# A change to a kernel

A Trainium2 kernel in raw Bass. Each change is traced through the code before it is run; then its result is given, and at the end why.

## The inputs

From the reference program:

~~~python
D_MODEL = 1024
BATCH = 1
SEQ = 1024
DEPTH = 1
DEC_BATCH = 8
DEC_SEQ = 4
PAST_LEN = 2048
PAGE_SIZE = 128
M_HEADS = 4
M_HEAD_DIM = D_MODEL // 8
D_A = M_HEADS * M_HEAD_DIM
CONV_W = 4
M_CHUNK = 128
N_HEADS = 8
HEAD_DIM = D_MODEL // 16
D_B = N_HEADS * HEAD_DIM
KV_GROUPS = 2
HEADS_PER_GROUP = N_HEADS // KV_GROUPS
KV_W = KV_GROUPS * HEAD_DIM
CMP_STRIDE = 16
CMP_BLOCK = 2 * CMP_STRIDE
SLC_BLOCK = 64
N_SELECT = 16
WINDOW = 512
Q_BLOCK = 128
D_FF = -(-8 * D_MODEL // (3 * 256)) * 256
RMS_EPS = 1e-6
NEG = -1e30
BIG = 1e30
SIZES = (2 * D_A, D_A, D_A, M_HEADS, M_HEADS, D_B, KV_W, KV_W, KV_W, KV_W, KV_W, KV_W, 3 * N_HEADS, 2 * D_MODEL)
SPLITS = tuple(int(s) for s in np.cumsum(SIZES)[:-1])
D_IN = sum(SIZES)
kernel_name = "hybrid_mlstm_nsa_decoder_step"
~~~

The reference program's inputs, by name, type and shape:

~~~text
x_prompt: float32 [1, 1024, 1024]
x_sample: float32 [8, 4, 1024]
cache_k_cmp: float32 [1, 160, 128, 2, 64]
cache_v_cmp: float32 [1, 160, 128, 2, 64]
cache_k_slc: float32 [1, 160, 128, 2, 64]
cache_v_slc: float32 [1, 160, 128, 2, 64]
state_k_win: float32 [1, 8, 512, 2, 64]
state_v_win: float32 [1, 8, 512, 2, 64]
state_conv: float32 [1, 8, 3, 1024]
state_C: float32 [1, 8, 4, 128, 128]
state_n: float32 [1, 8, 4, 128]
state_m: float32 [1, 8, 4]
page_table: int32 [8, 16]
norm_mix: float32 [1, 1024]
w_in: float32 [1, 1024, 5408]
b_in: float32 [1, 5408]
conv_w: float32 [1, 4, 1024]
conv_b: float32 [1, 1024]
cmp_pos_k: float32 [1, 32, 64]
cmp_pos_v: float32 [1, 32, 64]
cmp_proj_k: float32 [1, 64, 64]
cmp_proj_v: float32 [1, 64, 64]
m_norm: float32 [1, 512]
w_a: float32 [1, 512, 1024]
w_b: float32 [1, 512, 1024]
w_o: float32 [1, 1024, 1024]
norm_ffn: float32 [1, 1024]
w_ffn_in: float32 [1, 1024, 5632]
w_ffn_out: float32 [1, 2816, 1024]
norm_final: float32 [1024]
~~~

## The kernel

This version passes the check below. Parts that the changes do not touch are left out, as marked.

~~~python
import math
from contextlib import ExitStack
import numpy as np
import concourse.bass as bass
from concourse import mybir
F32 = mybir.dt.float32
I32 = mybir.dt.int32
F32R = mybir.dt.float32r
U32 = mybir.dt.uint32
ALU = mybir.AluOpType
ACT = mybir.ActivationFunctionType
AX = mybir.AxisListType
P = 128
DM = 1024
KD = DM // P
SEQ = 1024
NB, NT = 8, 4
NS_TOK = NB * NT
TOK = SEQ + NS_TOK
QT = SEQ // P
# ... lines 21 to 26 left out
HG = NH // NG
# ... lines 28 to 43 left out
C_AQ, C_KV, C_G, C_MRG = 2056, 2568, 3336, 3360
# ... lines 45 to 51 left out
    def __init__(self, eng, sem, start=0):
        self.eng, self.sem, self.n = eng, sem, start
# ... lines 54 to 223 left out
        self.s_u, self.s_lf, self.s_f, self.s_m, self.s_arg, self.s_ws, self.s_reset = [
            tile(f"sample_{n}", [MH, NS_TOK]) for n in ("u", "lf", "F", "m", "arg", "ws", "reset")]
# ... lines 226 to 388 left out
def stage_project(k):
    nc, ps = k.nc, k.ps
    KB, NRAW, NSPLIT, LEAD = 4, 2, 3, 2
    PER = KD // KB
# ... lines 393 to 396 left out
    NBK = NJ * PER
# ... lines 398 to 412 left out
    w_h = [k.at(f"fm_w_h{i}", off + 2 * i * KB * 512, [P, KB, P], F32R) for i in range(NSPLIT)]
    w_l = [k.at(f"fm_w_l{i}", off + (2 * i + 1) * KB * 512, [P, KB, P], F32R) for i in range(NSPLIT)]
# ... lines 415 to 440 left out
    s_h, s_h_act = k.sem("h_ready_dve"), k.sem("h_ready_act")
# ... lines 442 to 444 left out
    s_wh, s_wl, s_used = k.sem("fm_w_h"), k.sem("fm_w_l"), k.sem("fm_block_used")
# ... lines 446 to 454 left out
    def w_cols(j, kt):
        w_in = k.w_in[0].rearrange("(k p) n -> p k n", p=P)[:, kt:kt + KB]
# ... lines 457 to 481 left out
    with nc.Block() as block:
        @block.sync
        def _(sp):
# ... lines 485 to 517 left out
            for n in range(NRAW, NBK):
                load(n)
                j, late = n // PER - 4, n % PER == 0
# ... lines 521 to 549 left out
        def _(pool):
# ... lines 551 to 563 left out
            def split(n):
                pool.wait_ge(s_wh, n + 1)
                pool.tensor_tensor(w_l[n % NSPLIT][:], raw[n % NRAW][:], w_h[n % NSPLIT][:].bitcast(F32), ALU.subtract)\
                    .then_inc(s_wl, 1)
# ... lines 568 to 579 left out
        def _(act):
# ... lines 581 to 607 left out
            def root(lot):
                a, b = X_LOTS[lot]
                act.wait_ge(s_mean, lot + 1)
                act.activation(k.rstd_x[:, a:b], k.rstd_x[:, a:b], ACT.Sqrt).then_inc(s_root, 1)
# ... lines 612 to 626 left out
            def split(n):
                if n >= NBK:
                    return
                act.wait_ge(s_raw[n % NRAW], full_at[n])
                if n >= NSPLIT:
                    act.wait_ge(s_used, n - NSPLIT + 1)
                act.copy(w_h[n % NSPLIT][:], raw[n % NRAW][:]).then_inc(s_wh, 1)
# ... lines 634 to 642 left out
            def evac(j):
# ... lines 644 to 661 left out
                elif kind == "q":
# ... lines 663 to 665 left out
                    ins = act.activation(chunks(k.aq[:, i, :]), src, ACT.Identity, bias=k.cols[:, b:b + 1],
                                         scale=k.q_scale[:, i:i + 1])
# ... lines 668 to 837 left out
        def _(pe):
# ... lines 839 to 883 left out
            for n in range(NBK):
# ... lines 885 to 891 left out
                for kt in range(KB):
# ... lines 893 to 896 left out
                    if kt == KB - 1:
                        mm.then_inc(s_used, 1)
# ... lines 899 to 919 left out
def stage_mlstm(k):
    nc, ps = k.nc, k.ps
    V1 = MD + 1
    def first_queries(pool):
# ... lines 924 to 930 left out
        pool.tensor_tensor(k.q_l0[0][0:HD], src[0:HD], k.q_hh[0][0:HD].bitcast(F32), ALU.subtract).then_inc(s_q0, 1)
# ... lines 932 to 957 left out
    block_of, ws_b = work("in_sample", [NS_TOK, NB]), work("ws_by_sample", [NS_TOK, NB, MH])
    assert off <= k.TOP
    k.Q_OFF = k.CMP_END + 2 * HG * (SEQ + k.LW + HD) * 4
# ... lines 961 to 982 left out
    n_c, n_n, s_zero = k.sem("C_loaded"), k.sem("n_loaded"), k.sem("mlstm_zeroed")
# ... lines 984 to 986 left out
    s_num, s_dc, s_c, s_var, s_root = (k.sem("num_product"), k.sem("dC_product"), k.sem("C_updated"),
# ... lines 988 to 997 stand in the diff
        return (P if c < S else NS_TOK), slice(c * P, min((c + 1) * P, TOK))
# ... lines 999 to 1005 left out
    with nc.Block() as block:
# ... lines 1007 to 1016 left out
        def _(pool):
            pool.memset(C_p[:], 0.0).then_inc(s_zero, 1)
            pool.memset(block_of[:], 1.0).then_inc(s_zero, 1)
            pool.wait_ge(s_zero, 2)
            pool.affine_select(out=block_of[:], in_=block_of[:], compare_op=ALU.is_ge, fill=0.0, base=0,
                               pattern=[[-NT, NB]], channel_multiplier=1).then_inc(s_zero, 1)
            pool.wait_ge(s_zero, 3)
            pool.affine_select(out=block_of[:], in_=block_of[:], compare_op=ALU.is_ge, fill=0.0, base=NT - 1,
                               pattern=[[NT, NB]], channel_multiplier=-1).then_inc(s_zero, 1)
# ... lines 1026 to 1057 left out
            for c in range(S):
                pool.wait_ge(s_exp, MH * (c + 1))
                if c == 4:
                    pool.wait_ge(s_num, 3)
                    pool.wait_ge(s_qi, 3)
                    pool.memset(q_b, 0.0).then_inc(s_zero, 1)
# ... lines 1064 to 1078 left out
        def _(pe):
            pe.wait_ge(n_n, 16)
            pe.transpose(ps[:, DC, 0:NB * MH], n_in[:], k.ident[0:NB * MH, 0:NB * MH]).then_inc(s_nt, 1)
            def ahead(c):
# ... lines 1083 to 1100 left out
                for h in range(MH):
                    mm = pe.matmul(heads(ST, n)[0:n, h], k.qk[:, MH + h, t], k.qk[:, h, t], start=True, stop=True)
# ... lines 1103 to 1105 left out
                for h in range(MH):
                    mm = pe.transpose(ps[0:n, KT, h * P:(h + 1) * P], k.qk[:, MH + h, t], k.ident[:])
# ... lines 1108 to 1114 stand in the diff
            ahead(0)
            for c in range(S + 1):
# ... lines 1117 to 1121 left out
                if c >= BACK:
                    turn_out(c - BACK, DC + 1)
# ... lines 1124 to 1127 left out
                if c == 0:
                    pe.wait_ge(s_zero, 1)
# ... lines 1130 to 1141 left out
                if c >= BACK:
                    pe.wait_ge(s_at, c - BACK + 1)
# ... lines 1144 to 1150 left out
                else:
                    for b in range(NB):
# ... lines 1153 to 1157 left out
                                           start=True, stop=True)
                        mm.then_inc(s_dc, 1)
# ... lines 1160 to 1169 stand in the diff
            pe.transpose(ps[0:NB * MH + MH, KT, 0:P], n_cols[:], k.ident[:]).then_inc(s_nt, 1)
        @block.scalar
        def _(act):
            def exponentials(c):
# ... lines 1174 to 1177 left out
                for h in range(MH):
                    act.activation(weight[0:n, h, 0:n], heads(BCM, n)[0:n, h], ACT.Exp,
                                   bias=k.gate_cols[0:n, c, 0, h:h + 1]).then_inc(s_exp, 1)
            def weighted_keys(c):
# ... lines 1182 to 1184 left out
                for h in range(MH):
                    ins = act.activation(kws[c % 2][:, h, :], ps[:, KT, h * P:(h + 1) * P], ACT.Copy,
                                         scale=k.gate_cols[:, c, 3, h:h + 1])
                ins.then_inc(s_kws, 1)
            def keep(c):
                act.wait_ge(s_num, c + 1)
                for h in range(0, MH, 2):
                    ins = act.copy(num_of(c)[:, h:h + 2, :].rearrange("p h v -> p (h v)"), ps[:, NUM + h // 2, 0:2 * V1])
                ins.then_inc(s_kept, 1)
            def root(lot):
                c0, c1, n = lots[lot]
                act.wait_ge(s_var, lot + 1)
                act.activation(tmp[0:n, c0:c1, :], tmp[0:n, c0:c1, :], ACT.Sqrt).then_inc(s_root, 1)
            def normed(c):
                n, t = tokens(c)
                act.wait_ge(s_r, 1 if c < S // 2 else 2 if c < S else 3)
                for h in range(MH):
# ... lines 1202 to 1208 stand in the diff
            for c in range(S):
                if c + 1 < S:
# ... lines 1211 to 1214 left out
                if c < 3 * NG:
# ... lines 1216 to 1218 left out
                    act.copy(h, src).then_inc(s_keys_h, 1)
# ... lines 1220 to 1223 left out
            def sample_keys(b):
                if b > 1:
                    act.wait_ge(s_dc, S + b - 1)
                for h in range(MH):
                    ins = act.activation(kws[b % 2][0:NS_TOK, h, :], ps[0:NS_TOK, KT, h * P:(h + 1) * P], ACT.Copy,
                                         scale=ws_b[:, b, h:h + 1])
                ins.then_inc(s_kws, 1)
            act.wait_ge(s_kt, S + 1)
            act.wait_ge(s_ws, 1)
            act.wait_ge(s_dc, S)
            sample_keys(0)
            sample_keys(1)
# ... lines 1236 to 1244 stand in the diff
            link = Chain(dve, s_chain)
            dve.wait_ge(s_nt, 1)
            dve.tensor_copy(C_s[:, :, MD], ps[:, DC, 0:NB * MH]).then_inc(s_nt, 1)
            def scaled_queries(c):
# ... lines 1249 to 1252 left out
                else:
                    dve.wait_ge(s_zero, 5)
# ... lines 1255 to 1259 left out
            def weights(c):
                n, t = tokens(c)
                dve.wait_ge(s_st, c + 1)
                dve.wait_ge(s_mask, c + 1 if c < S else S + 2)
                dve.tensor_tensor(wt[c % 2][0:n, :, 0:n], heads(ST, n)[0:n], weight[0:n, :, 0:n], ALU.mult)\
# ... lines 1265 to 1274 stand in the diff
                for b in range(NB):
                    dve.wait_ge(s_dc, S + b + 1)
                    for h in range(MH):
                        i = b * MH + h
# ... lines 1279 to 1285 stand in the diff
                    dve.wait_ge(s_kept, c + 1)
                else:
                    dve.wait_ge(s_num, c + 1)
                for h in range(MH):
                    src = num_of(c)[:, h] if c < S else pair(NUM, h)[0:n]
# ... lines 1291 to 1317 left out
            def gated_output(c, bank):
                n, t = tokens(c)
                dve.wait_ge(s_hnt, c + 1)
                for h in range(MH):
                    ins = dve.scalar_tensor_tensor(k.aT[:, h, t], heads(bank, n)[:, h],
# ... lines 1323 to 1331 stand in the diff
                    scaled_queries(c + 1)
# ... lines 1333 to 1337 left out
                if c >= BACK:
                    gated_output(c - BACK, DC + 1)
                if 1 <= c <= 3 * NG:
                    src, h, l = key_parts(c - 1)
                    dve.wait_ge(s_keys_h, c)
                    dve.tensor_tensor(l, src, h.bitcast(F32), ALU.subtract)
# ... lines 1344 to 1349 left out
class SampleTables:
    def __init__(self, k):
# ... lines 1352 to 1364 left out
        self.before = k.at("block_before", off, [P, NBLK, NBLK])
# ... lines 1366 to 1385 left out
        at = [[k.Q_OFF + 8192 + (2 * part + kd) * 2048 for kd in range(2)]
              + [self.hole[2 + 2 * part + kd] for kd in range(2)]
              + [k.HT_OFF + 16384 + part * 8192 + kd * 2048 for kd in range(4)] for part in range(2)]
        self.h = [[k.at(f"hT_first{part}{kd}", at[part][kd], [P, 512], F32R) for kd in range(KD)] for part in range(2)]
        self.w_raw = [k.at(f"early_w_raw{i}", self.hole[6 + i], [P, 4, P]) for i in range(2)]
        self.s_h = [k.sem(f"hT_first_loaded{i}") for i in range(4)]
        self.s_wraw = [k.sem(f"early_w_raw_full{i}") for i in range(2)]
    def load_h(self, k, sp, kd):
        for part in range(2):
            sp.dma_start(self.h[part][kd][:].bitcast(F32), k.hT_copy[part, :, kd, 0:512]).then_inc(self.s_h[kd // 2], 16)
    def load_weights(self, k, sp, m):
        c, kt = C_MRG + m // 2 * P, m % 2 * 4
# ... lines 1398 to 1460 left out
def stage_nsa_prompt(k):
# ... lines 1462 to 1464 left out
    WT = LW // P
    SLEN = SEQ + LW + HD
    NS, NPT, NTB, LAG = 2 * HG, 6, 3, 3
    off = k.CMP_END
    s_buf = [k.at(f"scores{i}", off + i * SLEN * 4, [P, SLEN]) for i in range(NS)]
# ... lines 1470 to 1477 left out
    part = k.at("out_part", off, [P, HG * P])
# ... lines 1479 to 1494 left out
    factor = [k.at(f"row_factor{i}", off + 64 * i, [P, 3 * HG]) for i in range(2)]
    off += 128
    assert off <= k.ROWS_OFF
    batches = [(0, qt) for qt in range(QT)] + [(1, qt) for qt in reversed(range(QT))]
    NBAT = len(batches)
# ... lines 1500 to 1509 left out
    tiles = [(b, n, t) for b, (_, qt) in enumerate(batches) for n, t in enumerate(key_tiles(qt))]
    first_tile = [min(x for x, t in enumerate(tiles) if t[0] == b) for b in range(NBAT)] + [len(tiles)]
    def steps_at(b, n):
        count = first_tile[b + 1] - first_tile[b]
        if b + 1 == NBAT:
            return []
        return [s for s in range(2 * HG) if s * count * 3 // (8 * HG) == n]
    def factors_at(b):
        count = first_tile[b + 1] - first_tile[b]
        return max((2 * HG - 1) * count * 3 // (8 * HG) + 1, count - 4)
    k.sample = SampleTables(k)
# ... lines 1521 to 1526 stand in the diff
    s_qh, s_q, s_last = k.sem("queries_h"), k.sem("queries"), k.sem("new_keys_kept")
# ... lines 1528 to 1536 left out
    with nc.Block() as block:
# ... lines 1538 to 1550 left out
        def _(pool):
            def scale_win_cmp(b):
                m = min(batches[b][1] + 1, WT) * P
                for u in range(b * HG, (b + 1) * HG):
                    i = u % HG
                    s = s_buf[u % NS][:, SEQ:SEQ + m]
                    pool.wait_ge(s_fac, u // 2 + 1)
# ... lines 1558 to 1592 left out
        def _(pe):
            def scores_slc(u):
# ... lines 1595 to 1600 left out
                keys = (qt + 1) * P
# ... lines 1602 to 1608 left out
            def scores_win_cmp(u):
# ... lines 1610 to 1613 left out
                first, keys = max(0, qt - WT + 1) * P, (qt + 1) * P
                for a in range(0, keys - first, 512):
                    m = min(512, keys - first - a)
# ... lines 1617 to 1620 left out
                pe.matmul(ps[:, 3, P:P + HD], q_l0[b % 2][:, i, :], k.cmp_hl[g][:], start=False, stop=True)\
                  .then_inc(s_b, 1)
# ... lines 1623 to 1629 stand in the diff
                    pe.wait_ge(s_cmp, HG * (b + 1))
                if x >= NTB:
                    pe.wait_ge(s_pl, x - NTB + 1)
                for i in range(HG):
                    mm = pe.transpose(ps[0:m, 4 + x % NTB, i * P:(i + 1) * P], s_buf[(b * HG + i) % NS][:, col:col + m],
                                      k.ident[:])
                mm.then_inc(s_turn, 1)
            def pv(x):
                b, n, (branch, kt, _, m) = tiles[x]
                g, _ = batches[b]
# ... lines 1640 to 1665 left out
        def _(act):
            def exp_slc(u):
                b, i = u // HG, u % HG
                keys = (batches[b][1] + 1) * P
# ... lines 1670 to 1673 left out
            def exp_win_cmp(u):
                b, i = u // HG, u % HG
                s = s_buf[u % NS]
                act.wait_ge(s_tb, u + 1)
                for br, (a, m) in ((WINB, (SEQ, min(batches[b][1] + 1, WT) * P)), (CMP, (SEQ + LW, NCB))):
                    ins = act.activation(s[:, a:a + m], s[:, a:a + m], ACT.Exp, bias=top[:, u % NS, br:br + 1], scale=-1.0,
                                         accum_out=sums[b % 2][:, br * HG + i:br * HG + i + 1])
                ins.then_inc(s_eb, 1)
            def high_part(x):
                b, n, (_, _, _, m) = tiles[x]
                act.wait_ge(s_turn, x + 1)
                if x == 4:
                    act.wait_ge(s_vl, 3 * NG)
# ... lines 1687 to 1692 stand in the diff
                if b:
                    act.wait_ge(s_out, b)
                act.copy(part[own_rows(g), :], ps[other_rows(g), 7, :]).then_inc(s_part, 1)
            def value_high(n):
                src, h, _ = value_parts(VALUES[n])
                act.copy(h, src).then_inc(s_vh, 1)
            value_high(0)
            for u in range(HG):
                exp_slc(u)
                exp_win_cmp(u)
                if u:
# ... lines 1704 to 1709 stand in the diff
                    out_part(b - 1)
# ... lines 1711 to 1716 stand in the diff
            link = Chain(dve, s_chain)
            def room(u):
# ... lines 1719 to 1721 left out
            def biased_slc(u):
                b, h = u // HG, batches[u // HG][0] * HG + u % HG
                keys = (batches[b][1] + 1) * P
# ... lines 1725 to 1729 left out
                dve.tensor_tensor_reduce(s_buf[u % NS][:, 0:keys], two[:, 0:keys], k.dist[:, SEQ - keys:SEQ], -SLOPES[h],
                                         -3 * NEG, ALU.add, ALU.min, top[:, u % NS, 0:1]).then_inc(s_ta, 1)
            def biased_win_cmp(u):
# ... lines 1733 to 1738 left out
                dve.tensor_tensor_reduce(s[:, SEQ:SEQ + win], two[:, 0:win], k.dist[:, SEQ + LW - win:SEQ + LW], -SLOPES[h],
                                         -3 * NEG, ALU.add, ALU.min, top[:, u % NS, 1:2])
                dve.tensor_tensor_reduce(s[:, SEQ + LW:SEQ + LW + NCB], ps[:, 3, P:P + NCB],
                                         k.dist[:, SEQ + LW + 56 - 8 * qt:][:, 0:NCB], -SLOPES[h], -3 * NEG, ALU.add, ALU.min,
                                         top[:, u % NS, 2:3]).then_inc(s_tb, 1)
            def factors(u):
                b, i = u // HG, u % HG
                g, qt = batches[b]
                f = factor[b % 2][:].rearrange("p (b i) -> p i b", i=HG)[:, i - 1:i + 1, :]
                total = sums[b % 2][:].rearrange("p (b i) -> p i b", i=HG)[:, i - 1:i + 1, :]
# ... lines 1749 to 1754 stand in the diff
                ins = dve.tensor_tensor(f, f, k.gates[:, qt, g * HG + i - 1:g * HG + i + 1, :], ALU.mult)
                if qt == 0:
                    link(ins)
                    ins = dve.tensor_scalar(f[:, :, CMP:], f[:, :, CMP:], k.has_cmp[:], None, ALU.mult)
# ... lines 1759 to 1769 stand in the diff
                dve.tensor_tensor(pt_l[x % NPT][0:m, :], ps[0:m, 4 + x % NTB, :], pt_h[x % NPT][0:m, :].bitcast(F32),
                                  ALU.subtract).then_inc(s_pl, 1)
            def out_sum(b):
                g, qt = batches[b]
# ... lines 1774 to 1777 left out
            def value_low(n):
                src, h, l = value_parts(VALUES[n])
                dve.wait_ge(s_vh, n + 1)
                dve.tensor_tensor(l, src, h.bitcast(F32), ALU.subtract).then_inc(s_vl, 1)
# ... lines 1782 to 1803 left out
def stage_nsa_samples(k):
# ... lines 1805 to 1812 left out
    q_pad, new_bias, same, token_of, rel_c, before, rel = (t.q_pad, t.new_bias, t.same, t.token_of, t.rel_c, t.before,
                                                           t.rel)
# ... lines 1815 to 1817 left out
    KB, NW, NBLOCK = 4, 2, 4 * KD
    k.merge_raw = [k.at(f"merge_raw{i}", k.ROWS_OFF + i * KB * 512, [P, KB, P]) for i in range(5)]
    assert 4 * KB * 512 <= PAST * 4
    w_h = [k.at(f"early_w_h{i}", k.SPARE_OFF + i * 4096, [P, KB, P], F32R) for i in range(NW)]
    w_l = [k.at(f"early_w_l{i}", k.SPARE_OFF + i * 4096 + 2048, [P, KB, P], F32R) for i in range(NW)]
# ... lines 1823 to 1832 left out
    def between(i):
        return t.hole[i] + 2048
    kt = k.at("sample_kT", between(7), [P, PAST])
# ... lines 1836 to 1854 left out
    tops, neg_tops, sums, factor = col("s_top", 3), col("s_neg_top", 3), col("s_sum", 3), col("s_factor", 3)
    padded = col("cmp_probs_padded", 4 * (NBLK + 1))
    part, imp, rank = col("block_part", NBLK), col("importance", NBLK), col("block_rank", NBLK)
# ... lines 1858 to 1861 left out
    assert 2 * NBLK * NBLK * 4 + 64 <= NTILE * P * 4
    s_chain, s_zero = k.sem("s_chain"), k.sem("s_zeroed")
    s_wraw, s_ha = t.s_wraw, t.s_h
# ... lines 1865 to 1868 left out
    s_turn, s_scores, s_cmp_scores = k.sem("s_k_turned"), k.sem("s_scores_done"), k.sem("s_cmp_scores")
    s_ev = [k.sem("s_turn_evac_act"), k.sem("s_turn_evac_dve")]
    s_tables = k.sem("s_tables_ready")
    s_neg, s_exp, s_pb, s_ranked = k.sem("s_neg_ready"), k.sem("s_exps"), k.sem("s_blocks_ready"), k.sem("s_ranked")
# ... lines 1873 to 1878 stand in the diff
              + [(SNEW, NS_TOK), (WNEW, NS_TOK), (CMP, NC)])
# ... lines 1880 to 1904 left out
    with nc.Block() as block:
        @block.sync
        def _(sp):
            w_in = k.w_in[0].rearrange("(k p) n -> p k n", p=P)
            def windows(n):
# ... lines 1910 to 1912 left out
                if n >= 2:
                    h_, kv_, b_ = loads[n - 2]
                    sp.wait_ge(s_xw_used if kv_ else s_scores, HALF * h_ + b_ + 1)
# ... lines 1916 to 1927 left out
            gate_weights(3)
# ... lines 1929 to 1936 stand in the diff
                if kind == "value" and h == 1 and b in (1, 2):
# ... lines 1938 to 1940 left out
                if kind in ("score", "value"):
# ... lines 1942 to 1957 stand in the diff
        @block.gpsimd
        def _(pool):
# ... lines 1960 to 1975 left out
            pool.memset(padded[:], 0.0).then_inc(s_zero, 1)
# ... lines 1977 to 1994 left out
        def _(pe):
# ... lines 1996 to 2036 left out
            def keys(h, b, n):
# ... lines 2038 to 2045 left out
            def scores(h, b):
# ... lines 2047 to 2056 left out
                mm.then_inc(s_scores, 1)
# ... lines 2058 to 2100 left out
        def evacuate(eng, copy, which, h, n):
# ... lines 2102 to 2106 left out
            if n == IMP:
                if h:
                    eng.wait_ge(s_ranked, h)
                copy(imp[:], src[:, 0:NBLK]).then_inc(s_ev[which], 1)
                return
            n -= n > IMP
            if n < HALF * KLOTS:
                b, c = n // KLOTS, n % KLOTS
                done = HALF * h + b
                if done:
                    eng.wait_ge(s_scores, done)
                dst = kt[:, c * 512:(c + 1) * 512] if c < KLOTS - 1 else ktw[:]
                copy(dst, src).then_inc(s_ev[which], 1)
# ... lines 2120 to 2123 left out
            if a + 4 <= STRIDE + WA:
                copy(pt[:, a:a + 4, :].rearrange("p c q -> p (c q)"), src).then_inc(s_ev[which], 1)
# ... lines 2126 to 2130 left out
        def _(act):
            def high_part(m):
# ... lines 2133 to 2137 left out
                act.copy(w_h[m % NW][:], w_raw[m % NW][:]).then_inc(s_wh, 1)
# ... lines 2139 to 2147 left out
            for i, (kind, h, b, n) in enumerate(points):
                if (kind, h, b, n) == ("key", 0, 0, 1):
                    high_part(1)
                if kind == "cmp":
                    act.wait_ge(s_neg, 2 * h + 1)
# ... lines 2153 to 2156 left out
                elif kind == "imp":
                    evacuate(act, act.copy, 0, h, IMP)
                elif kind == "soft" and n:
                    act.wait_ge(s_neg, 2 * h + 2)
# ... lines 2161 to 2164 left out
                elif kind == "prob":
                    evacuate(act, act.copy, 0, h, HALF * KLOTS + 1 + n)
                for m in blocks_done(i):
# ... lines 2168 to 2173 stand in the diff
            dve.wait_ge(s_zero, 1)
            for h in range(2):
# ... lines 2176 to 2179 left out
                dve.tensor_scalar(neg_tops[:, 2:3], tops[:, 2:3], -1.0, None, ALU.mult).then_inc(s_neg, 1)
# ... lines 2181 to 2218 left out
                dve.wait_ge(s_scores, HALF * (h + 1))
# ... lines 2220 to 2234 left out
                dve.tensor_scalar(neg_tops[:, 0:2], tops[:, 0:2], -1.0, None, ALU.mult).then_inc(s_neg, 1)
                dve.wait_ge(s_exp, 2 * h + 2)
                link(dve.reciprocal(factor[:, 0:2], sums[:, 0:2]))
                link(dve.tensor_tensor(factor[:, 0:2], factor[:, 0:2], row_gates[:, h, 0:2], ALU.mult))
                dve.tensor_scalar(score[:, SLC:SNEW + NS_TOK], score[:, SLC:SNEW + NS_TOK], factor[:, 0:1], None, ALU.mult)
                dve.tensor_scalar(score[:, WINC:WNEW + NS_TOK], score[:, WINC:WNEW + NS_TOK], factor[:, 1:2], None,
# ... lines 2241 to 2246 stand in the diff
                for g in range(NG):
                    rows = slice(g * HD, (g + 1) * HD)
# ... lines 2249 to 2253 left out
class Back:
    KB = 4
    NRAW, NSPLIT, LEAD = 5, 3, 2
# ... lines 2257 to 2260 left out
    NSLOT = 4
# ... lines 2262 to 2268 left out
    def __init__(self, k):
        self.k = k
        KB, HT, HC = self.KB, self.HT, self.HC
# ... lines 2272 to 2281 left out
        W = R
# ... lines 2283 to 2286 left out
        assert M + 8 * cell <= k.TOP
        y_at = [(k.AT_OFF, k.QK_OFF + half, k.QK_OFF), (W + 26624, k.TOP - half, W + 26624 + half)]
        assert y_at[1][2] + half == M + cell and M + cell <= k.AT_OFF and k.QK_OFF + 2 * half <= first_half + cell
# ... lines 2290 to 2292 left out
        rings = [(first_half + 2 * cell, "merge"), (W + 14336, "o")]
        assert rings[0][0] + self.NSPLIT * 4096 <= k.TOP - half
        self.w_h = [k.at(f"{n}_w_h{i}", off + i * 4096, [P, KB, P], F32R) for off, n in rings for i in range(self.NSPLIT)]
        self.w_l = [k.at(f"{n}_w_l{i}", off + i * 4096 + 2048, [P, KB, P], F32R) for off, n in rings
                    for i in range(self.NSPLIT)]
        off = k.SPARE2_OFF
        self.sig = [k.at(f"merge_sigmoid{i}", off + i * TOK * 4, [P, TOK]) for i in range(2)]
        self.tmp = k.at("merge_product", off + 2 * TOK * 4, [P, 4, HC])
        assert off + 3 * TOK * 4 <= k.HB_OFF
# ... lines 2302 to 2306 left out
        self.e_rows = [k.at(f"early_rows{i}", off + 4224 + i * DM * 4, [P, DM]) for i in range(2)]
        self.g_final = k.at("norm_final_cols", off + 12672, [P, KD])
        assert off + 8448 + 5120 <= k.HT_OFF and off + 12672 + 32 <= k.HT_OFF
# ... lines 2310 to 2377 left out
        for n, (_, _, n_dmas) in enumerate(loads):
# ... lines 2379 to 2385 stand in the diff
        self.s_x = [k.sem(f"x_rows_loaded{i}") for i in range(2)]
# ... lines 2387 to 2423 left out
        kind, f, i, kt, load = self.granules[g]
# ... lines 2425 to 2431 left out
        which, kt = {"p1": (0, 0), "p2": (0, self.KB), "p4": (1, self.KB)}[name]
# ... lines 2433 to 2439 left out
        kind, f, i, kt, load = self.granules[g]
# ... lines 2441 to 2450 left out
        at = [(c + kt - a_, self.MIX[name]) for h in (0, 1) for h_, a_, b, name, c in self.act_groups
              if h_ == h and a_ <= kt < b]
        return [self.mix_r[c][:, row] for c, row in at]
    def weight_sum(self, eng, f, i):
        KB, KD_, load = self.KB, 2 * self.KB, f
# ... lines 2456 to 2466 left out
def stage_back(k):
    nc, ps = k.nc, k.ps
    m = Back(k)
    KB, NRAW, NSPLIT, LEAD, NM, NBK = m.KB, m.NRAW, m.NSPLIT, m.LEAD, m.NM, m.NBK
    HT, HC, GT, AHEAD, NSLOT, FRAW = m.HT, m.HC, m.GT, m.AHEAD, m.NSLOT, m.FRAW
# ... lines 2472 to 2491 left out
    with nc.Block() as block:
        @block.sync
        def _(sp):
            w_in = k.w_in[0].rearrange("(k p) n -> p k n", p=P)
            w_a, w_o = (w[0].rearrange("(k p) n -> p k n", p=P) for w in (k.w_a, k.w_o))
# ... lines 2497 to 2499 left out
            def ffn_load(n):
                if n >= NLOAD:
                    return
                if n == 1:
                    sp.wait_ge(m.s_used, NBK)
# ... lines 2505 to 2526 left out
            for n, (src, kt, f) in enumerate(m.blocks):
# ... lines 2528 to 2531 left out
                if m.raw_before[n] >= 0:
                    sp.wait_ge(m.s_l, m.raw_before[n] + 1)
# ... lines 2534 to 2538 left out
                elif src == "a":
                    sp.dma_start(slot[:], w_a[:, :, cols]).then_inc(full, 16)
                elif src == "o":
                    sp.dma_start(slot[:], w_o[:, kt:kt + KB, cols]).then_inc(full, 16)
                else:
                    c = C_MRG + (src == "gate_b") * DM + f * P
                    sp.dma_start(slot[:], w_in[:, kt:kt + KB, c:c + P]).then_inc(full, 16)
# ... lines 2546 to 2604 left out
        def _(act):
            def split(n):
                if n >= NBK:
                    return
                act.wait_ge(m.s_raw[m.raw_slot[n]], m.full_at[n])
                if n >= NSPLIT:
                    act.wait_ge(m.s_used, n - NSPLIT + 1)
                act.copy(m.w_h[m.split_slot(n)][:], m.raw[m.raw_slot[n]][:]).then_inc(m.s_h, 1)
            def early_gate(g):
                if g >= 2 * KD:
                    return
                f, part = g // 2, g % 2
                if f:
# ... lines 2618 to 2625 stand in the diff
                split(n + LEAD)
                if n == 0:
                    for kd in range(HG):
                        act.copy(m.b_h[:, kd, :], k.bT[:, kd, :]).then_inc(m.s_xh, 1)
                if src.startswith("gate") and m.ends[n]:
# ... lines 2631 to 2635 left out
                    act.wait_ge(m.s_used, n + 1)
# ... lines 2637 to 2640 left out
            act.wait_ge(m.s_used, LAST_GATE)
            def y_high(hf, kd):
                act.wait_ge(m.s_y, 2 * kd + hf + 1)
                if hf and kd == 0:
                    act.wait_ge(m.s_used, NM)
                act.copy(m.y_h[hf][:, kd, :], m.y[hf][:, kd, :]).then_inc(m.s_xh, 1)
# ... lines 2647 to 2659 left out
            def root(n):
                rs = m.rs[:, :, n % 2, :]
                act.wait_ge(m.s_ms, n + 1)
                act.activation(rs, rs, ACT.Sqrt).then_inc(m.s_root, 1)
            def weighted(po):
# ... lines 2665 to 2669 left out
                elif hf:
                    act.wait_ge(m.s_used, NBK if f % KB == 3 else NM + 2 * KD)
# ... lines 2672 to 2675 left out
            def mixed_high(n, hf, kt, rows):
                c = m.cell(hf, kt)
                act.wait_ge(m.s_mix, n + 1)
                act.copy(m.mix_r[c][:, rows, 0, :], m.mix[c][:, rows, 1, :]).then_inc(m.s_mixh, 1)
            def granule_high(g):
# ... lines 2681 to 2683 left out
                if g < NSLOT:
                    act.wait_ge(m.s_used, min(NBK, NBK - 2 + g))
                else:
                    act.wait_ge(m.s_fused, m.granule_done[g - NSLOT])
                act.copy(m.part(m.f_h[g % NSLOT], g), m.weights(g)).then_inc(m.s_fh, 1)
            def act_high(a):
# ... lines 2690 to 2700 left out
                act.copy(m.act_parts(hf, kt, a)[0], src).then_inc(m.s_ah, 1)
# ... lines 2702 to 2725 left out
            for kd in range(KD):
                if kd == 0:
                    act.wait_ge(m.s_used, NM - 3)
                y_high(0, kd)
            for po in range(2 * KD):
# ... lines 2731 to 2733 left out
                act.copy(m.half(k.x1[:, f, :], hf), src).then_inc(m.s_xt_copied, 1)
# ... lines 2735 to 2780 left out
            for g in range(NIN, NG_):
# ... lines 2782 to 2789 left out
                if t is not None:
# ... lines 2791 to 2793 left out
                    act.copy(m.e_rows[t % 2][0:XT].rearrange("p (a n) -> p a n", a=2), ps[0:XT, 6:8, :]).then_inc(m.s_ec, 1)
# ... lines 2795 to 2806 left out
        def _(dve):
            link = Chain(dve, m.s_chain)
            def split(n):
                if n >= NBK:
                    return
                dve.wait_ge(m.s_h, n + 1)
                i = m.split_slot(n)
                dve.tensor_tensor(m.w_l[i][:], m.raw[m.raw_slot[n]][:], m.w_h[i][:].bitcast(F32), ALU.subtract)\
                   .then_inc(m.s_l, 1)
# ... lines 2816 to 2823 stand in the diff
                split(n + LEAD)
# ... lines 2825 to 2830 left out
                if src in "ab":
                    part = int(src == "b")
                    dve.wait_ge(m.s_sig, 2 * f + part + 1)
                    dve.wait_ge(m.s_used, n + 1)
# ... lines 2835 to 2856 left out
            def mean(n):
                dve.wait_ge(m.s_tot, n + 1)
                dve.tensor_scalar(m.rs[:, :, n % 2, :], m.pair(6), 1.0 / DM, EPS, ALU.mult, ALU.add).then_inc(m.s_ms, 1)
# ... lines 2860 to 2867 left out
            def mix_rest(hf, kt):
# ... lines 2869 to 2872 left out
                dve.tensor_tensor(rows[:, 6], rows[:, 4], rows[:, 2], ALU.subtract).then_inc(m.s_mix, 1)
            def mixed_low(n, hf, kt, rows):
                c = m.cell(hf, kt)
                dve.wait_ge(m.s_mixh, n + 1)
                dve.tensor_tensor(m.mix_r[c][:, rows, 1, :], m.mix[c][:, rows, 1, :], m.mix_r[c][:, rows, 0, :].bitcast(F32),
                                  ALU.subtract).then_inc(m.s_mixl, 1)
            def granule_low(g):
# ... lines 2880 to 2882 left out
                dve.tensor_tensor(m.part(m.f_l[g % NSLOT], g), m.weights(g), m.part(m.f_h[g % NSLOT], g).bitcast(F32),
                                  ALU.subtract).then_inc(m.s_fl, 1)
            def act_lower(a):
# ... lines 2886 to 2890 left out
                dve.tensor_tensor(l, m.act_column(hf, kt)[0], h.bitcast(F32), ALU.subtract).then_inc(m.s_al, 1)
# ... lines 2892 to 2909 left out
            for po in range(2 * KD):
# ... lines 2911 to 2928 left out
                if po == 2 * KD - 1:
                    dve.wait_ge(m.s_l, NBK)
# ... lines 2931 to 3059 left out
        def _(pe):
# ... lines 3061 to 3119 left out
            for s, (f, i, hs) in enumerate(m.slots):
                g, name = 7 * f + i, m.ORDER[i]
                w_h, w_l = m.f_h[g % NSLOT], m.f_l[g % NSLOT]
# ... lines 3123 to 3212 left out
            for g in range(L0, NG_):
# ... lines 3214 to 3218 left out
                w_h, w_l = m.f_h[g % NSLOT], m.f_l[g % NSLOT]
# ... lines 3220 to 3246 left out
class Kit:
# ... lines 3248 to 3250 left out
    def at(self, name, offset, shape, dtype=F32):
        return self.nc.alloc_sbuf_tensor_at(name, shape, dtype, offset=self.BASE + offset)
# ... lines 3253 to 3260 left out
    def sem(self, name):
        s = self.nc.alloc_semaphore(name)
        self.stage_sems.append(s)
        return s
# ... lines 3265 to 3268 left out
    HT_OFF = 15136
    ROWS_OFF = HT_OFF + KD * TOK * 4
    KT_OFF = ROWS_OFF + TT * R_END * 4
# ... lines 3272 to 3277 left out
    WORK_OFF = PACK_OFF + 2 * TOK * 4
    CMP_OFF = KT_OFF + 2 * TOK * 4
# ... lines 3280 to 3285 stand in the diff
    with ExitStack() as ctx:
        k = Kit(nc, ctx)
        (k.x_prompt, k.x_sample, k.cache_k_cmp, k.cache_v_cmp, k.cache_k_slc, k.cache_v_slc, k.state_k_win,
         k.state_v_win, k.state_conv, k.state_C, k.state_n, k.state_m, k.page_table, k.norm_mix, k.w_in, k.b_in,
         k.conv_w, k.conv_b, k.cmp_pos_k, k.cmp_pos_v, k.cmp_proj_k, k.cmp_proj_v, k.m_norm, k.w_a, k.w_b, k.w_o,
# ... lines 3291 to 3298 left out
        k.merge_raw_full = [ctx.enter_context(nc.semaphore(f"merge_raw_full{i}")) for i in range(5)]
# ... lines 3300 to 3302 left out
        k.gate_cols = k.sb("gate_cols", [P, TT, 4, MH])
# ... lines 3304 to 3351 left out
    arrays, ins, outs = {}, [], []
# ... lines 3353 to 3361 left out
~~~

## The check

Each version is built for the chip and then run in the instruction-level simulator with its race detector on. The run must end, and the outputs must be finite and agree with the reference within bounds. A version can fail by a data race, a semaphore race, a deadlock, NaN or inf, wrong values, a read of memory that it has not written, or a refusal by the build. The simulator fills memory that was never written with NaN and refuses most reads of bytes that still belong to an earlier tile.

## Change 1, to the kernel above

~~~diff
--- before.py
+++ after.py
@@ -988,10 +988,11 @@
                                        k.sem("var_ready"), k.sem("root_ready"))
     s_hn, s_hnt, s_at, s_out, s_chain = (k.sem("hn_ready"), k.sem("hn_turned"), k.sem("aT_ready"),
                                          k.states_stored, k.sem("mlstm_chain"))
+    s_hn_s = k.sem("hn_samples_ready")
     s_kept, s_r, s_ws = k.sem("num_kept"), k.sem("ln_scale_ready"), k.sem("sample_weights")
     s_nt, s_nr, s_cp_out = k.sem("n_turned"), k.sem("n_rows_ready"), k.sem("C_prompt_stored")
     BCM, BCI, ST, KT, NUM, DC = 0, 1, 2, 3, 4, 6
-    LATE = (ST, NUM)
+    LATE = (ST, ST, NUM, ST, NUM)
     S = QT
     BACK = S // 2 + 1
     def tokens(c):
@@ -1108,7 +1109,10 @@
                 mm.then_inc(s_kt, 1)
             def turn_out(c, bank):
                 n, _ = tokens(c)
-                pe.wait_ge(s_hn, c + 1)
+                if c < S:
+                    pe.wait_ge(s_hn, c + 1)
+                else:
+                    pe.wait_ge(s_hn_s, 1)
                 for h in range(MH):
                     mm = pe.transpose(heads(bank, n)[:, h], num_of(c)[0:n, h, 0:MD], k.ident[0:n, 0:n])
                 mm.then_inc(s_hnt, 1)
@@ -1160,10 +1164,12 @@
                         if b < BACK:
                             late = S - BACK + 1 + b
                             if b == 1:
-                                pe.wait_ge(s_hn, S + 1)
+                                pe.wait_ge(s_at, late)
+                            if b == 2:
+                                pe.wait_ge(s_hn_s, 1)
                             if b > 1:
                                 pe.wait_ge(s_at, late - 1)
-                            turn_out(late, LATE[b % 2])
+                            turn_out(late, LATE[b])
             pe.wait_ge(s_c, MH * (S + NB))
             pe.wait_ge(s_at, S + 1)
             pe.wait_ge(s_nt, 3)
@@ -1202,7 +1208,7 @@
                     src = num_of(c)[:, h, 0:MD] if c < S else pair(NUM, h)[0:n, 0:MD]
                     ins = act.activation(num_of(c)[0:n, h, 0:MD], src, ACT.Identity, bias=shift[0:n, c, h:h + 1],
                                          scale=r[0:n, c, h:h + 1])
-                ins.then_inc(s_hn, 1)
+                ins.then_inc(s_hn if c < S else s_hn_s, 1)
             exponentials(0)
             weighted_keys(0)
             exponentials(1)
@@ -1236,9 +1242,12 @@
             root(1)
             for c in range(S // 2, S):
                 normed(c)
-            root(2)
-            normed(S)
-            for b in range(2, NB):
+                if c == S // 2 + 1:
+                    root(2)
+                    normed(S)
+                if c < S - 1:
+                    sample_keys(c - S // 2 + 2)
+            for b in range(S // 2 + 1, NB):
                 sample_keys(b)
         @block.vector
         def _(dve):
@@ -1265,10 +1274,6 @@
                    .then_inc(s_wt, 1)
             def sample_states():
                 n, c = NS_TOK, S
-                for b in range(NB):
-                    ins = dve.tensor_scalar(ws_b[:, b, :], k.gate_cols[0:n, c, 3, :], block_of[:, b:b + 1], None,
-                                            ALU.mult)
-                ins.then_inc(s_ws, 1)
                 scale_and_shift(1)
                 statistics(S)
                 scale_and_shift(2)
@@ -1279,7 +1284,7 @@
                         dve.scalar_tensor_tensor(C_s[:, i, :], C_s[:, i, :], k.decay[:, h, QT + b:QT + b + 1],
                                                  pair((DC, BCM)[b % 2], h), ALU.mult, ALU.add).then_inc(s_c, 1)
                     if b < BACK:
-                        gated_output(S - BACK + 1 + b, LATE[b % 2])
+                        gated_output(S - BACK + 1 + b, LATE[b])
             def statistics(c):
                 n, t = tokens(c)
                 if c < S:
@@ -1323,9 +1328,17 @@
                                                    k.cols[:, k.c_m_norm + h:k.c_m_norm + h + 1], k.aT[:, h, t],
                                                    ALU.mult, ALU.mult)
                 ins.then_inc(s_at, 1)
+            def sample_weights():
+                dve.wait_ge(s_zero, 4)
+                for b in range(NB):
+                    ins = dve.tensor_scalar(ws_b[:, b, :], k.gate_cols[0:NS_TOK, S, 3, :], block_of[:, b:b + 1], None,
+                                            ALU.mult)
+                ins.then_inc(s_ws, 1)
             scaled_queries(0)
             weights(0)
             for c in range(S + 1):
+                if c == 3:
+                    sample_weights()
                 if c:
                     prompt_state(c - 1)
                 if c < S:
@@ -1521,6 +1534,7 @@
     s_a, s_b = k.sem("slc_scores"), k.sem("win_cmp_scores")
     s_ta, s_tb = k.sem("slc_biased"), k.sem("win_cmp_biased")
     s_slc, s_win, s_cmp = k.sem("slc_scaled"), k.sem("win_scaled"), k.sem("cmp_scaled")
+    s_slc_act = k.sem("slc_scaled_on_act")
     s_ea, s_eb, s_fac, s_chain = k.sem("slc_exp"), k.sem("win_cmp_exp"), k.sem("factors_ready"), k.sem("nsa_chain")
     s_turn, s_pv, s_out = k.sem("probs_turned"), k.sem("pv_product"), k.sem("nsa_out")
     s_ph, s_pl, s_part = k.sem("probsT_h"), k.sem("probsT_l"), k.sem("out_part_copied")
@@ -1623,7 +1637,8 @@
             def turn(x):
                 b, n, (branch, _, col, m) = tiles[x]
                 if n == 0:
-                    pe.wait_ge(s_slc, HG * (b + 1))
+                    pe.wait_ge(s_slc, HG // 2 * (b + 1))
+                    pe.wait_ge(s_slc_act, HG // 2 * (b + 1))
                 if branch == WINB and tiles[x - 1][2][0] == SLC:
                     pe.wait_ge(s_win, HG * (b + 1))
                 if branch == CMP:
@@ -1687,6 +1702,12 @@
                 if x >= NPT:
                     act.wait_ge(s_pv, x - NPT + 1)
                 act.copy(pt_h[x % NPT][0:m, :], ps[0:m, 4 + x % NTB, :]).then_inc(s_ph, 1)
+            def scale_slc(u):
+                b, i = u // HG, u % HG
+                keys = (batches[b][1] + 1) * P
+                s = s_buf[u % NS]
+                act.wait_ge(s_fac, u // 2 + 1)
+                act.activation(s[:, 0:keys], s[:, 0:keys], ACT.Copy, scale=factor[b % 2][:, i:i + 1]).then_inc(s_slc_act, 1)
             def out_part(b):
                 g, _ = batches[b]
                 act.wait_ge(s_pv, first_tile[b + 1])
@@ -1704,6 +1725,8 @@
                     value_high(u)
             value_high(4)
             value_high(5)
+            scale_slc(1)
+            scale_slc(3)
             for x, (b, n, _) in enumerate(tiles):
                 high_part(x)
                 if b and n == LAG - 1:
@@ -1711,6 +1734,10 @@
                 for s in steps_at(b, n):
                     u = (b + 1) * HG + s // 2
                     (exp_win_cmp if s % 2 else exp_slc)(u)
+                    if s == 6:
+                        scale_slc(u - 2)
+                if n == factors_at(b) and b + 1 < NBAT:
+                    scale_slc((b + 2) * HG - 1)
             out_part(NBAT - 1)
         @block.vector
         def _(dve):
@@ -1749,6 +1776,7 @@
                 dve.wait_ge(s_ea, u + 1)
                 dve.wait_ge(s_eb, u + 1)
                 if u >= 2 * HG:
+                    dve.wait_ge(s_slc_act, u // 2 + 1 - HG)
                     dve.wait_ge(s_win, u + 1 - 2 * HG)
                     dve.wait_ge(s_cmp, u + 1 - 2 * HG)
                 link(dve.reciprocal(f, total))
@@ -1759,11 +1787,10 @@
                 ins.then_inc(s_fac, 1)
                 dve.wait_ge(s_fac, u // 2 + 1)
                 keys = (qt + 1) * P
-                for v in (u - 1, u):
-                    c = v % HG
-                    s = s_buf[v % NS]
-                    dve.tensor_scalar(s[:, 0:keys], s[:, 0:keys], factor[b % 2][:, c:c + 1], None, ALU.mult)\
-                       .then_inc(s_slc, 1)
+                c = (u - 1) % HG
+                s = s_buf[(u - 1) % NS]
+                dve.tensor_scalar(s[:, 0:keys], s[:, 0:keys], factor[b % 2][:, c:c + 1], None, ALU.mult)\
+                   .then_inc(s_slc, 1)
             def low_part(x):
                 b, n, (_, _, _, m) = tiles[x]
                 dve.wait_ge(s_ph, x + 1)
@@ -1873,6 +1900,10 @@
     s_p, s_pv, s_out, s_slc_used = k.sem("s_probs_ready"), k.sem("s_pv_product"), k.sem("s_out_evac"), k.sem("s_x_used")
     s_xw_used, s_o, s_ot = k.sem("s_xw_used"), k.sem("s_out_rows"), k.sem("s_out_turned")
     s_hb = k.sem("hT_rest_loaded")
+    k.s_merge_h, k.s_merge_l = k.sem("w_h_ready"), k.sem("w_l_ready")
+    first_w = [[k.at(f"first_merge_w_{part}{i}", k.MERGE_W_OFF + i * 4096 + n * 2048, [P, KB, P], F32R)
+                for n, part in enumerate("hl")] for i in range(2)]
+    assert between(7) <= k.MERGE_W_OFF and k.MERGE_W_OFF + 2 * 4096 <= k.Q_OFF + 8192
     loads = [(h, kv, b) for h in range(2) for kv in range(2) for b in range(HALF)]
     KLOTS = (STRIDE + WA) // 4
     ptiles = ([(SLC + j * P, P) for j in range(STRIDE)] + [(WINC + a * P, P) for a in range(WA)]
@@ -1929,8 +1960,20 @@
             windows(1)
             def h_rest(part, kd):
                 sp.dma_start(k.h_b[part][:, kd:kd + 2, :].bitcast(F32), k.hT_copy[part, :, kd:kd + 2, GT:]).then_inc(s_hb, 16)
+            def merge_weights():
+                sp.wait_ge(s_neg, 4)
+                for n in range(4):
+                    f, kt = 0, n % 2 * KB
+                    if n == 2:
+                        sp.dma_start(k.merge_raw[n][:], k.w_a[0].rearrange("(k p) n -> p k n", p=P)[:, :, 0:P])\
+                          .then_inc(k.merge_raw_full[n], 16)
+                    else:
+                        c = C_MRG + (n == 3) * DM
+                        sp.dma_start(k.merge_raw[n][:], w_in[:, kt if n < 2 else 0:(kt if n < 2 else 0) + KB, c:c + P])\
+                          .then_inc(k.merge_raw_full[n], 16)
             for i, (kind, h, b, n) in enumerate(points):
                 if (kind, h, b) == ("value", 1, 0):
+                    merge_weights()
                     sp.wait_ge(s_wused, NBLOCK)
                     for kd in range(0, KD, 2):
                         h_rest(1, kd)
@@ -1942,16 +1985,6 @@
                     windows(2 * HALF * h + HALF * (kind == "value") + b + 2)
                 for m in blocks_done(i):
                     gate_weights(m + 2 * NW)
-            sp.wait_ge(s_neg, 4)
-            for n in range(4):
-                f, kt = 0, n % 2 * KB
-                if n == 2:
-                    sp.dma_start(k.merge_raw[n][:], k.w_a[0].rearrange("(k p) n -> p k n", p=P)[:, :, 0:P])\
-                      .then_inc(k.merge_raw_full[n], 16)
-                else:
-                    c = C_MRG + (n == 3) * DM
-                    sp.dma_start(k.merge_raw[n][:], w_in[:, kt if n < 2 else 0:(kt if n < 2 else 0) + KB, c:c + P])\
-                      .then_inc(k.merge_raw_full[n], 16)
             sp.wait_ge(s_hb, 16 * KD)
             for i in range(2):
                 sp.wait_ge(s_sig_out[i], 16 * KD)
@@ -2168,6 +2201,10 @@
                     if m % 2:
                         gate(m // 2)
                     high_part(m + NW)
+            act.wait_ge(s_scores, NB)
+            for n in range(2):
+                act.wait_ge(k.merge_raw_full[n], 16)
+                act.copy(first_w[n][0][:], k.merge_raw[n][:]).then_inc(k.s_merge_h, 1)
         @block.vector
         def _(dve):
             link = Chain(dve, s_chain)
@@ -2241,6 +2278,11 @@
                                   ALU.mult).then_inc(s_p, 1)
                 for n in range(HALF * KLOTS + 1, LOTS):
                     evacuate(dve, dve.tensor_copy, 1, h, n)
+                if h:
+                    for n in range(2):
+                        dve.wait_ge(k.s_merge_h, n + 1)
+                        dve.tensor_tensor(first_w[n][1][:], k.merge_raw[n][:], first_w[n][0][:].bitcast(F32),
+                                          ALU.subtract).then_inc(k.s_merge_l, 1)
                 dve.wait_ge(s_pv, h + 1)
                 dve.tensor_copy(o_rows[:], ps[:, 4, 0:GD]).then_inc(s_o, 1)
                 dve.wait_ge(s_ot, h + 1)
@@ -2379,7 +2421,8 @@
             count[n % self.FRAW] += 16 * n_dmas
             self.load_full.append(count[n % self.FRAW])
         self.s_raw = k.merge_raw_full
-        self.s_h, self.s_l, self.s_used = k.sem("w_h_ready"), k.sem("w_l_ready"), k.sem("w_block_used")
+        self.s_h, self.s_l, self.s_used = k.s_merge_h, k.s_merge_l, k.sem("w_block_used")
+        assert rings[0][0] == k.MERGE_W_OFF
         self.s_xh, self.s_xl = k.sem("operand_h_ready"), k.sem("operand_l_ready")
         self.s_early = [k.sem(f"early_gate_loaded{i}") for i in range(2)]
         self.s_sig, self.s_mul, self.s_y = k.sem("merge_sigmoids"), k.sem("merge_products"), k.sem("y_ready")
@@ -2618,8 +2661,6 @@
                     act.wait_ge(m.s_mul, g - 1)
                 act.dma_start(m.sig[part][:, 0:GT], k.gate_copy[part * KD + f]).then_inc(m.s_early[part], 16)
             early_gate(0)
-            for n in range(LEAD):
-                split(n)
             for kd in range(MH):
                 act.copy(m.a_h[:, kd, :], k.aT[:, kd, :]).then_inc(m.s_xh, 1)
             for n, (src, _, f) in enumerate(m.blocks[:NM]):
@@ -2816,8 +2857,6 @@
             def split_operand(src, h, l, kd, n):
                 dve.wait_ge(m.s_xh, n + 1)
                 dve.tensor_tensor(l[:, kd, :], src[:, kd, :], h[:, kd, :].bitcast(F32), ALU.subtract).then_inc(m.s_xl, 1)
-            for n in range(LEAD):
-                split(n)
             for kd in range(MH):
                 split_operand(k.aT, m.a_h, m.a_l, kd, kd)
             for n, (src, _, f) in enumerate(m.blocks[:NM]):
@@ -3280,6 +3319,7 @@
     CMP_END = QK_OFF + (HD + GD) * 4
     TOP = 229376 - 16512 - 32
     LW, LC = (WIN // P + 1) * P, 120
+    MERGE_W_OFF = ROWS_OFF + 45632 + 6 * 14 * (TOK // 4) * 4
 STAGES = [stage_project, stage_mlstm, stage_nsa_prompt,
           stage_nsa_samples, stage_back]
 def build(nc, ins, outs):
~~~

### Trace

1. Hunks in diff order.
- mLSTM: new `s_hn_s`; `LATE` becomes five banks (ST=2, NUM=4).
- `turn_out` waits on `s_hn` or `s_hn_s`. The PE sample loop waits `s_at` at b=1 and `s_hn_s` at b=2. `normed(S)` increments `s_hn_s`.
- ACT interleaves `normed`, `root(2)` and `sample_keys`.
- DVE computes `ws_b` at c=3.
- NSA prompt: odd slc rows are scaled on ACT under `s_slc_act`; PE `turn` and DVE `factors` wait on it.
- NSA samples: merge weight DMAs move earlier. Blocks 0 and 1 are split into `first_w` at `MERGE_W_OFF`, with `k.s_merge_h/l`.
- Back: takes over these semaphores and drops the LEAD splits.

2. ACT order with S=8, BACK=5: `sample_keys(0)`, `(1)`, `root(1)`; c=4: `normed(4)`, `sample_keys(2)`; c=5: `normed(5)`, `root(2)`, `normed(8)`, `sample_keys(3)`; c=6: `normed(6)`, `sample_keys(4)`; c=7: `normed(7)`; then keys 5, 6, 7 from `range(5, 8)`. Each sample occurs once, in order, so `s_kws` counts and the `kws[b % 2]` slots keep their meaning.

3. PE banks: b=0 turns chunk 4 into ST. b=1 turns chunk 5 into ST after `s_at >= 5`, which is `gated_output(4)`, the reader of ST. b=2 turns chunk 6 into NUM after `s_hn_s >= 1`: `normed(8)` has read NUM, and it needs `s_r >= 3`, which follows `statistics(S)`. b=3 turns chunk 7 into ST after `s_at >= 6`, the reader of chunk 5. b=4 turns chunk 8 into NUM after `s_at >= 7`, the reader of chunk 6. The Trainium skill's PSUM page asks that engines be kept apart by bank, and these waits do so. DVE reads the same `LATE[b]`.

4. Can ACT, PE and DVE lock? `sample_keys(2)` needs `s_dc >= 9`, PE's b=0 product, issued before `turn_out(4)`. `root(2)` needs `statistics(8)`, which DVE reaches after `scale_and_shift(1)`; that needs only `root(1)`, already issued. `normed(8)` then needs `scale_and_shift(2)`, after `root(2)`. `sample_keys(3)` needs `s_dc >= 10`: PE b=1 comes after `turn_out(4)`, whose `normed(4)` is done. `sample_keys(5)` needs 12: PE b=3 comes after `turn_out(6)`, with `normed(6)` earlier on ACT. `turn_out(7)` needs `normed(7)`, which precedes `sample_keys(5)`. No cycle.

5. Does `num_of(8)`, now written before `normed(6)`, overwrite a live chunk? The definition of `num_of` is left out. In the old order PE waited `s_hn, S + 1` before turning chunks 5 to 7, so all of those had to survive `normed(8)`. Chunk 4 was unordered with it, so the passing version cannot alias it either.

6. `sample_weights` waits `s_zero >= 4`: the two memsets give 2, the affine selects 3 and 4, and the query memset only 5. The printed pool order makes 4 mean `block_of` is complete. The old `s_ws` also implied that DVE had finished `prompt_state(7)` and the sample's scaled queries. For the latter, PE consumes the scaled queries itself at c=8 before its sample products. For `prompt_state(7)` against the b=0 write of DC, the deciding `s_c` wait in PE's loop would be in the omitted lines. `gated_output(3)` of DC+1 is closed by `pe.wait_ge(s_at, c - BACK + 1)`, which is 4. The DC question stays as a residual risk.

7. Prompt scaling: HG=4, NS=8. `factors(1)` gives `s_fac`=1 and `factors(3)` gives 2. DVE scales u=0 and 2, ACT scales 1 and 3; `s_slc` and `s_slc_act` each reach 2 per batch, and PE waits for 2(b+1) on both. At b=15 that is 32 of 32. `scale_slc(u)` waits `s_fac >= u // 2 + 1`; the DVE call behind that increment waited `s_ea >= u + 1`, so the exponentials have landed. Copy with a per-partition `scale` has the form already used in `weighted_keys`; the operands are SBUF.

8. Reuse of `factor[b % 2]`: `factors(9)` waits `s_slc_act >= 1` (row 1), `factors(11)` waits 2 (row 3). That is exactly the reader two batches back. `s_buf` reuse still goes through PE's turn, which now follows ACT's write.

9. ACT order in the tile loop: at s=6, u=(b+1)·4+3, so `scale_slc(u - 2)` takes row 1 of the next batch; row 3 follows at `factors_at(b)`. For a 3-tile batch, `s*9//32` puts s=4..7 at n=1 and `factors_at` is 2, inside the batch. The next batch's first turn can block PE, but the turn that ACT's last `high_part` needs is an earlier one. Where DVE calls the first `factors` lies in omitted lines; if later than s=6's tile, ACT would stall against `low_part`. The hook's index fits a DVE call beside step 6, but this is not shown.

10. Samples stage SP: `merge_weights()` waits `s_neg >= 4` before the value loads continue. By `score(1,3)` the call is `windows(13)`, whose own wait needs `s_scores >= 8`, so every score operand is loaded. `s_neg`'s fourth increment needs nothing SP issues later in the printed lines; the next wait, `s_wused, NBLOCK`, stood there before. The DMA keeps its explicit guard `s_neg >= 4` on the row area at `ROWS_OFF`.

11. `first_w` bytes: 45632 + 6·14·264·4 = 134336; `ROWS_OFF` = 15136 + 33792 = 48928; so 183264 to 191456, below `TOP` = 212832. The printed asserts place it above `between(7)`, where `kt` (8192 bytes) starts, and end it by `Q_OFF + 8192`, where `SampleTables.h` begins. `kt` is dead once `s_scores` reaches NB=8 (two halves of four), which ACT waits for. Other tiles there would be in omitted lines.

12. ACT copies after all its points; DVE waits for them after its h=1 evacuations, so PE's probabilities do not depend on that wait. DVE subtracts after `s_merge_h` n+1. Raw slots 0 and 1 hold both halves of the f=0 gate block, and the ring offset is asserted equal to `MERGE_W_OFF`, with h and l at the same strides as Back's. The F32R high part and bitcast subtract match the existing splits.

13. Do the new `k.sem` semaphores survive into Back? `sem` appends to `stage_sems`, and its treatment is left out. `SampleTables`, built in the prompt stage, creates `s_h` and `s_wraw` by `k.sem`, and the samples stage takes them up under `s_wraw, s_ha`, with buffers laid in holes of the score area. That supports use across one stage boundary. Back then begins at count 2, and `split(n + LEAD)` with n=0 makes it 3, agreeing with `dve.wait_ge(m.s_h, n + 1)` for n=2. Removing the LEAD splits drops ACT's waits on the raw fills of 0 and 1, which now stand in the earlier stage.

14. Weighing: no failure follows from the printed lines. The riskiest access is the early write of `first_w` over `kt`, closed by `act.wait_ge(s_scores, NB)`; the remaining risks are the semaphore lifetime, the first `factors` position and the DC wait. The forecast is that the version will pass.

Verdict before the run: it passes the check (chance of passing: 73 in 100).

### Result

The version read memory that it had not written, or went out of bounds.

~~~text
RuntimeError: Attempt to read data for sbuf tensor merge_w_l0_11640 (id: 258) accessed memory that's potentially conflicting with
  - first_merge_w_l0_9813 (line 3291, 
~~~

## Trying a fix

The message says that a read through `merge_w_l0` (id 258) met bytes still belonging to `first_merge_w_l0`; line 3291 belongs to the latter, and the text is cut there. Change 1 splits blocks 0 and 1 in the samples stage into `first_w`. `Back` then makes new tensors over the same bytes: `rings[0][0] == k.MERGE_W_OFF`, low part at 2048. It drops the two LEAD splits, the first writes through those new tensors. Step 12 matched only addresses and strides. The first fault is in the low part of slot 0, but the high parts and slot 1 have the same slip. `Back` must use the tensors that were written. Sharing handles keeps the early splits; `k.merge_raw` already sets that example. No other printed buffer carried over shows this slip.

~~~diff
--- before.py
+++ after.py
@@ -1902,5 +1902,5 @@
     s_hb = k.sem("hT_rest_loaded")
     k.s_merge_h, k.s_merge_l = k.sem("w_h_ready"), k.sem("w_l_ready")
-    first_w = [[k.at(f"first_merge_w_{part}{i}", k.MERGE_W_OFF + i * 4096 + n * 2048, [P, KB, P], F32R)
+    first_w = k.first_w = [[k.at(f"first_merge_w_{part}{i}", k.MERGE_W_OFF + i * 4096 + n * 2048, [P, KB, P], F32R)
                 for n, part in enumerate("hl")] for i in range(2)]
     assert between(7) <= k.MERGE_W_OFF and k.MERGE_W_OFF + 2 * 4096 <= k.Q_OFF + 8192
@@ -2335,6 +2335,8 @@
         rings = [(first_half + 2 * cell, "merge"), (W + 14336, "o")]
         assert rings[0][0] + self.NSPLIT * 4096 <= k.TOP - half
-        self.w_h = [k.at(f"{n}_w_h{i}", off + i * 4096, [P, KB, P], F32R) for off, n in rings for i in range(self.NSPLIT)]
-        self.w_l = [k.at(f"{n}_w_l{i}", off + i * 4096 + 2048, [P, KB, P], F32R) for off, n in rings
+        self.w_h = [k.first_w[i][0] if n == "merge" and i < len(k.first_w) else
+                    k.at(f"{n}_w_h{i}", off + i * 4096, [P, KB, P], F32R) for off, n in rings for i in range(self.NSPLIT)]
+        self.w_l = [k.first_w[i][1] if n == "merge" and i < len(k.first_w) else
+                    k.at(f"{n}_w_l{i}", off + i * 4096 + 2048, [P, KB, P], F32R) for off, n in rings
                     for i in range(self.NSPLIT)]
         off = k.SPARE2_OFF
~~~

Slots 0 and 1 of the merge ring are now the very tensors written in the samples stage, for high and low parts alike, so the reads meet their own bytes. The list order and length stay, addresses and shapes are equal, and no wait or count moves. The old run reached the read of block 0, which suggests that the semaphores survive the stage boundary. A later fault, hidden until now, in values or left-out lines of the last stage is the remaining risk; a pass is likely. Chance of passing: 85 in 100.

The patched version passed the check.

The run confirms that shared tensors end the refusal and that no second fault hid behind it for this check; it was not run on a chip. The patch satisfies the check: reader and writer now name one tensor for both parts of both slots. The bytes addressed, the instructions and the waits are the same as before the patch, so it only quiets the check and changes nothing that a chip would do. It keeps the early splits and every other part of the change. The line that gives `Back` its raw slots is left out, so that it takes over `k.merge_raw` itself is inferred, not shown. No run tested the high parts or slot 1 alone.

## Why change 1 failed

The deciding rule comes from the check: most reads of bytes that still belong to an earlier tile, this one among them, are refused, whatever values they hold. Before the change, `Back` filled these slots itself by `split(n)` for its LEAD blocks, so writer and reader shared a tensor. A chip addresses bytes, which here hold the intended split weights in the same shape and dtype, so the refusal alone should harm nothing there (not run).

On a chip. Only the checker objects to this; by the code and the pages no harm to the result on a chip follows (not run).

The trace in hindsight. Step 12 went wrong: "the ring offset is asserted equal to `MERGE_W_OFF`, with h and l at the same strides as Back's." The arithmetic is right, but equal addresses were taken as enough for the hand-over. It did not ask under which tensor `Back` reads.

The printed code showed it: `k.at` calls `alloc_sbuf_tensor_at` each time, and the two sets carry different names.

Step 13 listed the ACT waits that went with the LEAD splits but not the lost writes under `Back`'s names. Step 14's "no failure follows from the printed lines" is therefore false, and the access it called riskiest, the early write over `kt`, is not the one refused. The risks it kept open (semaphore lifetime, the first `factors` position, the DC wait) are untouched by the repair, and the patched version carries them through the simulator. The byte sums in step 11 and the counts in steps 7, 8 and 10 recount correctly.

To carry over. When a change moves the first write of a buffer into an earlier stage, check that the later reader uses the very tensor that was written; a second allocation at the same offset is another tile to this checker, even where an assert proves the addresses equal.
